# A change to a kernel

A Trainium2 kernel in raw Bass. Each change is traced through the code before it is run; then its result is given, and at the end why.

## The inputs

From the reference program:

~~~python
D_MODEL = 1024
BATCH = 1
SEQ = 2048
DEPTH = 2
DEC_BATCH = 8
DEC_SEQ = 1
PAST_LEN = 16384
PAGE_SIZE = 128
MIX_WIDTH = D_MODEL
GLA_WIDTH = MIX_WIDTH // 2
RET_WIDTH = MIX_WIDTH - GLA_WIDTH
GLA_HEADS = 4
GLA_DV = GLA_WIDTH // GLA_HEADS
GLA_DK = GLA_DV // 2
GLA_RANK = 16
GLA_GATE_TAU = 16.0
RET_HEADS = 4
RET_DV = RET_WIDTH // RET_HEADS
RET_DK = RET_DV // 2
IN_COLS = (2 * GLA_HEADS * GLA_DK + 2 * GLA_WIDTH + GLA_RANK
           + 2 * RET_HEADS * RET_DK + 2 * RET_WIDTH)
CHUNK = 64
ROPE_BASE = 10000.0
EPS = 1e-6
GN_EPS = 1e-5
kernel_name = 'hymba_gla_retnet_hybrid_step'
F32 = jnp.float32
_drawn_inputs = setup_inputs
def setup_inputs(seed: int = 0) -> dict:
    key = jax.random.key(seed)
    ks = jax.random.split(key, 14)
    nrm = jax.random.normal
    return {
        'x_prompt': nrm(ks[0], (BATCH, SEQ, D_MODEL), F32),
        'x_sample': nrm(ks[1], (DEC_BATCH, DEC_SEQ, D_MODEL), F32),
        'state_gla': nrm(ks[2], (DEPTH, DEC_BATCH, GLA_HEADS, GLA_DK, GLA_DV), F32),
        'state_ret': nrm(ks[3], (DEPTH, DEC_BATCH, RET_HEADS, RET_DK, RET_DV), F32),
        'norm_w': 1.0 + 0.05 * nrm(ks[4], (DEPTH, D_MODEL), F32),
        'w_in': nrm(ks[5], (DEPTH, D_MODEL, IN_COLS), F32) * D_MODEL ** -0.5,
        'gla_w2': nrm(ks[6], (DEPTH, GLA_RANK, GLA_HEADS * GLA_DK), F32) * GLA_RANK ** -0.5,
        'gla_b': 0.1 * nrm(ks[7], (DEPTH, GLA_HEADS * GLA_DK), F32),
        'gla_norm_w': 1.0 + 0.05 * nrm(ks[8], (DEPTH, GLA_DV), F32),
        'ret_norm_w': 1.0 + 0.05 * nrm(ks[9], (DEPTH, RET_WIDTH), F32),
        'ret_norm_b': 0.02 * nrm(ks[10], (DEPTH, RET_WIDTH), F32),
        'w_out': nrm(ks[11], (DEPTH, MIX_WIDTH, D_MODEL), F32) * MIX_WIDTH ** -0.5,
        'final_norm_w': 1.0 + 0.05 * nrm(ks[12], (D_MODEL,), F32),
    }
def setup_inputs(seed=0):
    import zlib
    import numpy as np
    out = dict(_drawn_inputs(seed))
    spreads = {}
    factors = {'ret_norm_b': 5.104}
    for name, (base, spread) in spreads.items():
        noise = np.random.default_rng([zlib.crc32(name.encode()), seed]).standard_normal(out[name].shape)
        drawn = base * np.exp(spread * noise) if base else spread * noise
        out[name] = __import__('jax').numpy.asarray(drawn.astype(out[name].dtype))
    for name, factor in factors.items():
        out[name] = (out[name] * factor).astype(out[name].dtype)
    return out
~~~

## The kernel

This version passes the check below. Parts that the changes do not touch are left out, as marked.

~~~python
import itertools
from contextlib import ExitStack
import numpy as np
import concourse.bass as bass
from concourse import mybir
D, SEQ, DEPTH, DECB, PAST = 1024, 2048, 2, 8, 16384
HEADS, DK, DV, RANK = 4, 64, 128, 16
EPS, GN_EPS, TAU, ROPE_BASE = 1e-6, 1e-5, 16.0, 10000.0
TOK = 128
BLK = 512
TPB = BLK // TOK
NBLK = SEQ // BLK
KT = D // 128
GATE = KT * RANK
SLOTS = 33
RING = 3
AHEAD = 2
# ... lines 18 to 24 left out
V_SV, V_SN, V_SO = (13, 21), (16, 22), (17, 23)
# ... lines 26 to 29 left out
class Count:
    def __init__(self, sem, per, base=0):
        self.sem, self.per, self.base = sem, per, base
    def at(self, n, k):
        return n * self.per + (self.base + k)
def build(nc, d):
# ... lines 36 to 38 left out
    with ctx:
        def sb(name, shape, dt=f32):
            return ctx.enter_context(nc.sbuf_tensor(name, shape, dt))
        def sem(name):
            return ctx.enter_context(nc.semaphore(name))
# ... lines 44 to 46 left out
        xn = sb("xn", [128, TPB, D])
# ... lines 48 to 83 left out
        xvar = sb("xvar", [128, TPB])
        xrs = sb("xrs", [128, TPB])
        yrs = sb("yrs", [128, TPB])
        ident = sb("ident", [128, 128])
        keep = sb("keep", [128, BLK // 2])
        nb = sb("nb", [128, 2, 2, TPB])
        gmask = sb("gmask", [128, TOK], u8)
        rmask = sb("rmask", [128, HEADS * TOK])
        kdec = sb("kdec", [128, HEADS])
        qdec = sb("qdec", [128, 2, TOK])
        small = sb("small", [128, 16])
# ... lines 95 to 100 left out
        bias_row = sb("bias_row", [128, 1])
        gsum = sb("gsum", [128, 128])
# ... lines 103 to 109 left out
        xs, xsn = sb("xs", [128, 256]), sb("xsn", [128, 256])
        hs = sb("hs", [128, KT, 32])
        ms = sb("ms", [128, KT, 32])
# ... lines 113 to 122 left out
        sbn, sagg = sb("sbn", [128, 6]), sb("sagg", [128, 2])
        smsq, sms, svar, srs = sb("smsq", [128, 1]), sb("sms", [128, 2]), sb("svar", [128, 1]), sb("srs", [128, 1])
        bank = [ctx.enter_context(nc.psum_tensor(f"bank{i}", [128, 512], f32)) for i in range(8)]
# ... lines 126 to 137 stand in the diff
        gate_x = Count(sem("gate_x"), 2)
        kn_ps, kn_sb = Count(sem("kn_ps"), 4), Count(sem("kn_sb"), 4)
        att_ps, o_ps, st_ps, mt_ps = (Count(sem(n), 8) for n in ("att_ps", "o_ps", "st_ps", "mt_ps"))
        ht_ps = Count(sem("ht_ps"), 8)
        lr_sb, gate_l, ex_sb, em_sb = Count(sem("lr_sb"), 1), Count(sem("gate_l"), 6), Count(sem("ex_sb"), 2), Count(sem("em_sb"), 2)
        scan_sb, nb_sb = Count(sem("scan_sb"), 2), Count(sem("nb_sb"), 2)
        k_raw, v_sb, g_tanh, o_sb = Count(sem("k_raw"), 2), Count(sem("v_sb"), 8), Count(sem("g_tanh"), 8), Count(sem("o_sb"), 8)
        m_aff, mhi_sb, hhi_sb, h_sb = Count(sem("m_aff"), 4), Count(sem("mhi_sb"), 8), Count(sem("hhi_sb"), 8), Count(sem("h_sb"), 8)
        la_sb, q_raw, rope_st, qk_gla = Count(sem("la_sb"), 2), Count(sem("q_raw"), 2), Count(sem("rope_st"), 16), Count(sem("qk_gla"), 4)
        att_sb, sret_sb = Count(sem("att_sb"), 8), Count(sem("sret_sb"), 4)
# ... lines 148 to 155 stand in the diff
        v_out, v_in = sem("v_out"), Count(sem("v_in"), 128)
        xs_t, lrs_ps, lrs_sb, zt_ps, gx_ps, xsum_ps = (Count(sem(n), k) for n, k in (("xs_t", 1), ("lrs_ps", 1), ("lrs_sb", 1), ("zt_ps", 4), ("gx_ps", 1), ("xsum_ps", 1)))
        so_ps, od_sb, ot_ps = Count(sem("so_ps"), 2), Count(sem("od_sb"), 2), Count(sem("ot_ps"), 2)
        z_sb, zt_sb, gl_s, al_s, tg_s = (Count(sem(n), k) for n, k in (("z_sb", 6), ("zt_sb", 4), ("gl_s", 3), ("al_s", 1), ("tg_s", 2)))
# ... lines 160 to 166 left out
        def stage(h):
            i = buffer(h)
            if i < STAGED:
                return w_stage[:, i, :]
            return ss_row[:, 512 * (i - STAGED):512 * (i - STAGED) + 512] if i < STAGED + 4 else v_row[:, 512 * (i - STAGED - 4):512 * (i - STAGED - 4) + 512]
        def used(j):
            return j // (SLOTS - 1) * SLOTS + j % (SLOTS - 1) + 2 + RING
# ... lines 174 to 176 left out
        def load_half(act, h):
            if h >= DEPTH * NBLK * HALVES:
                return
            before = [p for p in range(max(0, h - STAGES), h) if buffer(p) == buffer(h)]
            if before:
                act.wait_ge(lo_done, before[-1] + 1)
                if in_decode(before[-1]):
                    act.wait_ge(slot_used, used(before[-1] // 2 // 2 * 2 + 1))
            elif h >= STAGES:
# ... lines 186 to 196 stand in the diff
            nc.scalar.activation(w_hi[:, h // 2 % RING, c], stage(h), ACT.Copy).then_inc(hi_done, 1)
        def split_lo(pool, h):
            if h >= DEPTH * NBLK * HALVES:
                return
            pool.wait_ge(hi_done, h + 1)
            r, c = h // 2 % RING, slice(512 * (h % 2), 512 * (h % 2) + 512)
            pool.tensor_tensor(w_lo[:, r, c], stage(h), w_hi[:, r, c].bitcast(f32), ALU.subtract).then_inc(lo_done, 1)
# ... lines 204 to 206 left out
        def wait_bank(eng, n, u, j):
            if j < 3:
                eng.wait_ge(proj.sem, proj.at(n, 3 * u + j + 1))
            else:
                eng.wait_ge(slot_used, n * SLOTS + (4 * u + 5 + RING))
        def tile_stats(vec, buf, t, halves=(0, 1)):
            for s in halves:
                i = vec.bn_stats(xbn[:, t, 6 * s:6 * s + 6], buf[:, t, 512 * s:512 * s + 512])
            return i
        def mean_square(vec, count, n):
# ... lines 217 to 224 left out
            vec.scalar_tensor_tensor(xvar[:, :], xms[:, :], EPS, xagg[:, :, 1], ALU.add, ALU.add).then_inc(count.sem, 1)
        def tile_mean_square(vec, s, t):
            vec.wait_ge(s, 4 * t + 1)
            apart()
            vec.bn_aggr(xagg[:, t, :], xbn[:, t, :]).then_inc(s, 1)
            vec.wait_ge(s, 4 * t + 2)
# ... lines 231 to 242 stand in the diff
        def next_norm(vec, m):
            vec.wait_ge(rstd_x.sem, rstd_x.at(m, 1))
            for t in range(TPB):
                i = vec.tensor_scalar(xn[:, t, :], xn[:, t, :], xrs[:, t:t + 1], None, ALU.mult)
            i.then_inc(xn_sb.sem, 1)
        def next_hi(act, m, k):
# ... lines 249 to 251 left out
            h4 = xn[:, :, 128 * k:128 * k + 128]
# ... lines 253 to 255 left out
        def next_lo(vec, m, k):
            vec.wait_ge(hhi_sb.sem, hhi_sb.at(m, k + 1))
# ... lines 258 to 269 stand in the diff
        @block.sync
        def _(sp):
            def window(n, w):
                sp.wait_ge(slot_used, n * SLOTS + (w + RING))
            def load_next(m, t):
# ... lines 275 to 277 left out
                c = m % NBLK * BLK + t * TOK
                sp.dma_start(xn[:, t, :], src[c:c + TOK, :]).then_inc(x_in.sem if m > 0 else x_first[t], 16)
            def load_nw(m):
                sp.dma_start(nw[:, :], d["nw_all"][m, :, :]).then_inc(nw_in.sem, 16)
            def store_out(n, t):
# ... lines 283 to 287 left out
                else:
                    sp.wait_ge(yn_sb.sem, yn_sb.at(b, t + 1))
                    sp.dma_start(d["y_prompt"][rows, :], yn[:, t, :]).then_inc(stored.sem, 16)
            def load_par(l):
                sp.dma_start(par[:, :], d["par"][l, :, :]).then_inc(par_in, 16)
                sp.dma_start(w2b[:, :], d["w2b"][l, :, :]).then_inc(par_in, 16)
                sp.dma_start(wg[:, :, :], d["wg"][l, :, :, :]).then_inc(par_in, 16)
# ... lines 295 to 307 left out
                        r = 32 * (2 * p + hh)
                        sp.dma_start(v_b[p][64 * hh:64 * hh + 64, :, :], d["v_s"][2 * l + g, r:r + DECB, :].unsqueeze(0).to_broadcast([64, DECB, DV])).then_inc(v_in.sem, 16)
# ... lines 310 to 319 stand in the diff
                    sp.wait_ge(rope_st.sem, rope_st.at(n - 1, 16))
                sp.dma_start(rope[:, :, :], d["rope"][b, :, :, :]).then_inc(rope_in.sem, 16)
                for w in range(20):
# ... lines 323 to 326 left out
                    if w == 3 and n < LAST:
                        sp.wait_ge(ht_ps.sem, ht_ps.at(n, 8))
                        sp.wait_ge(hlo_sb.sem, hlo_sb.at(n, 8))
# ... lines 330 to 333 left out
                    if b == 1:
                        if w == 3:
                            sp.wait_ge(lo_done, n * HALVES)
# ... lines 337 to 361 left out
                for t in range(TPB):
                    window(n, 25 + t)
                    sp.dma_start(y_t[:, t, :], src[b * BLK + t * TOK:b * BLK + t * TOK + TOK, :]).then_inc(res_in.sem, 16)
# ... lines 365 to 381 left out
            for t in range(TPB - 1):
                sp.wait_ge(ya_sb, t + 1)
                sp.dma_start(d["y_prompt"][first_row + TOK * t:first_row + TOK * t + TOK, :], yn[:, t, :]).then_inc(last_out, 16)
            sp.wait_ge(last_sb, 1)
            sp.dma_start(d["y_prompt"][first_row + 3 * TOK:first_row + 4 * TOK, 512:1024], yn[:, 3, 512:1024]).then_inc(last_out, 16)
# ... lines 387 to 392 left out
        def _(pool):
# ... lines 394 to 398 left out
            for c, (s, credit) in enumerate(((slot_used, RING), (stored.sem, 16), (y_add.sem, 8), (st_saved, 32))):
                pool.memset(tmp[:, 0, c:c + 1], 0.0).then_inc(s, credit)
            pool.wait_ge(sets, 5)
            def rsqrt(dst, src, s):
                pool.tensor_tensor(dst, src, half[0:dst.shape[0], 0:dst.shape[-1]], ALU.pow).then_inc(s, 1)
            def final_weight(t, c):
                pool.tensor_tensor(yn[:, t, c], y_t[:, t, c], fin_w[:, c], ALU.mult).then_inc(yw_sb, 1)
            def last_rows():
# ... lines 407 to 411 left out
                for t in range(TPB):
                    if t < TPB - 1:
                        pool.wait_ge(y_add.sem, y_add.at(LAST, 4 + t + 1))
# ... lines 415 to 425 stand in the diff
                    for w in range(SLOTS):
                        if w > 0:
                            split_lo(pool, n * HALVES + 2 * (w + AHEAD - 1))
                            split_lo(pool, n * HALVES + 2 * (w + AHEAD - 1) + 1)
                        if w == 16 and n % NBLK == 2:
                            pool.wait_ge(s_v.sem, s_v.at(l, V_NV))
                            rsqrt(srs[:, :], svar[:, :], s_p.sem)
                        for g, first in ((0, 10), (1, 22)):
                            t = w - first
                            if 0 <= t < TPB:
                                pool.wait_ge(ostat.sem, ostat.at(n, 3 * (t + 1) if g == 0 else 12 + 4 * (t + 1)))
                                rsqrt(rstd[:, t % 2, :], var[:, t % 2, :], rstd_o.sem)
                        if w == 19 and n < LAST:
                            pool.wait_ge(xstat.sem, xstat.at(n + 1, 4))
                            rsqrt(xrs[:, :], xvar[:, :], rstd_x.sem)
                        if w in (15, 20) and kind == 1:
                            pool.wait_ge(s_v.sem, s_v.at(l, V_SV[w // 20]))
                            rsqrt(ors[:, :], ovar[:, :], s_p.sem)
                        if 15 <= w < 19:
# ... lines 445 to 447 left out
                                pool.tensor_tensor(m_lo[:, g:g + 4, TOK * t:TOK * t + TOK], tmp[:, t % 2, :].rearrange("p (h n) -> p h n", h=4),
                                                   m_hi[:, g:g + 4, TOK * t:TOK * t + TOK].bitcast(f32), ALU.subtract).then_inc(mlo_sb.sem, 1)
                    if l == DEPTH - 1 and n < LAST:
                        pool.wait_ge(ystat.sem, ystat.at(n % NBLK, 4))
                        rsqrt(yrs[:, :], xvar[:, :], rstd_y.sem)
                blocks(l, body)
# ... lines 454 to 468 stand in the diff
                        pe.wait_ge(hlo_sb.sem, hlo_sb.at(n, 8))
                        if n == 0:
                            sample_transposed(l)
                        if kind == 0:
                            pe.wait_ge(par_in, l * 48 + 48)
                        for k in range(KT):
                            for hf in range(2):
                                r = slice(64 * hf + 32 * (k % 2), 64 * hf + 32 * (k % 2) + 32)
                                i = pe.matmul(ATT[r, 0:256].rearrange("p (t n) -> p t n", t=2), wg[:, k, :], xn[:, 2 * hf:2 * hf + 2, 128 * k:128 * k + 128], start=(k < 2), stop=(k >= 6))
                        i.then_inc(slot_used, 1)
                        if kind == 0:
                            pe.wait_ge(s_v.sem, s_v.at(l, V_H))
                            for k in range(KT):
                                i = pe.matmul(X[0:32, 128:136], wg[:, k, :], hs[:, k, 0:8], start=(k == 0), stop=(k == KT - 1))
                            i.then_inc(lrs_ps.sem, 1)
# ... lines 484 to 488 left out
                    def products(u, s, q):
                        r = (n * HALVES // 2 + 4 * u + s) % RING
                        for kk in range(2):
                            k = 2 * s + kk
                            if u >= 6:
                                k = (k + 4) % 8
                            a_hi, a_lo = (m_hi, m_lo) if u >= 6 else (h_hi, h_lo)
                            if u in (1, 4, 6, 7):
                                cols = slice(512 * kk, 512 * kk + 512)
                                tile = slice(TOK * q, TOK * q + TOK)
                                prods = [(a_hi[:, k, tile], w_hi[:, r, cols]), (a_hi[:, k, tile], w_lo[:, r, cols]), (a_lo[:, k, tile], w_hi[:, r, cols])]
                            else:
                                cols = slice(512 * kk + 128 * q, 512 * kk + 128 * q + 128)
                                prods = [(w_hi[:, r, cols], a_hi[:, k, :]), (w_hi[:, r, cols], a_lo[:, k, :]), (w_lo[:, r, cols], a_hi[:, k, :])]
                            for c, (x, y) in enumerate(prods):
                                i = pe.matmul(P[q][:, :], x, y, start=(s == 0 and kk == 0 and c == 0), stop=(s == 3 and kk == 1 and c == 2),
                                              skip_group_check=True)
                        return i
                    def last_slots():
                        pe.wait_ge(lo_done, DEPTH * NBLK * HALVES)
                        for q in range(4):
                            i = products(7, 2, q)
# ... lines 511 to 516 stand in the diff
                        for q in range(4):
                            if s == 0:
                                free_bank(u, q)
                            if u == 6 and s == 2:
                                pe.wait_ge(mlo_sb.sem, mlo_sb.at(n, 4 + q + 1))
                            i = products(u, s, q)
                            if q < 3 and s == 3:
                                i.then_inc(proj.sem, 1)
                        if kind == 0 and u < 6 and s % 2 == 1:
                            if s == 1:
                                free_sample_bank(u)
                            for k in range(2 * s - 2, 2 * s + 2):
                                for c in range(4):
                                    i = pe.matmul((ST if Z_BANK[u] == "S" else X)[32 * c:32 * c + 32, 0:128], hs[:, k, :], stage(first - 2 * s + k)[:, 128 * c:128 * c + 128],
# ... lines 531 to 541 left out
                        i.then_inc(slot_used, 1)
# ... lines 543 to 553 left out
                    def z_transposed(dst, u):
                        pe.wait_ge(z_sb.sem, z_sb.at(l, u + 1))
                        pe.transpose(dst, z_u, ident[:, :]).then_inc(zt_ps.sem, 1)
# ... lines 557 to 573 left out
                    def sample_work(w):
                        if kind == 0:
                            if w == 2:
                                pe.wait_ge(lrs_sb.sem, lrs_sb.at(l, 1))
                                for q in range(2):
                                    i = pe.matmul(X[:, 144 + 8 * q:152 + 8 * q], w2b[0:32, 128 * q:128 * q + 128], lr_s[:, :], start=True, stop=True)
                                i.then_inc(gx_ps.sem, 1)
                            if w == 6:
                                z_transposed(X[:, 256:384], 0)
                            if w == 13:
                                pe.wait_ge(o_sb.sem, o_sb.at(n, 4))
                                z_transposed(ATT[:, 0:128], 2)
                            if w == 17:
                                pe.wait_ge(zt_sb.sem, zt_sb.at(l, 2))
                                z_transposed(ATT[:, 0:128], 3)
                            if w == 25:
                                pe.wait_ge(o_sb.sem, o_sb.at(n, 8))
                                z_transposed(ATT[:, 0:128], 5)
                        if kind == 1:
                            if w == 11:
                                sample_outputs(0)
                            if w == 17:
                                sample_outputs(1)
                            if w == 18:
                                sample_outputs_t(0)
                            if w == 22:
                                sample_outputs_t(1)
                        if n % NBLK == 2 and w == 13:
                            sample_sum(l + 1)
# ... lines 603 to 685 left out
                    def mixed_t(g, t):
                        pe.wait_ge(normed.sem, normed.at(n, 4 * g + t + 1))
                        dst = X if g == 0 or t % 2 == 0 else ST
# ... lines 689 to 700 left out
                                pe.wait_ge(s_v.sem, s_v.at(l, V_SO[1]))
                        else:
                            pe.wait_ge(mix_sb.sem, mix_sb.at(n, 4 + t - 1))
# ... lines 704 to 720 stand in the diff
                            for p in range(2):
                                for hf, dst in ((0, ATT), (1, OB)):
                                    r = slice(64 * hf, 64 * hf + 64)
                                    i = pe.matmul(dst[:, 256 * p:256 * p + 256], w2b[r, 128 * p:128 * p + 128], lr_t[r, :], start=True, stop=True)
# ... lines 725 to 728 left out
                        for g, first in ((0, 8), (1, 20)):
                            t = w - first
# ... lines 731 to 742 left out
                        if 27 <= w < 31 and n < LAST:
                            for k in (2 * (w - 27), 2 * (w - 27) + 1):
# ... lines 745 to 750 left out
                                next_transpose(pe, n + 1, k)
                        if w == 31 and n % NBLK == NBLK - 1 and l < DEPTH - 1:
                            pe.wait_ge(mix_sb.sem, mix_sb.at(n, 8))
                            sample_transposed(l + 1)
                        sample_work(w)
                blocks(l, body)
# ... lines 757 to 769 stand in the diff
                        u = Z_READ.index(w)
                        if u in (2, 3, 5):
                            act.wait_ge(zt_ps.sem, zt_ps.at(l, {2: 1, 3: 2, 5: 3}[u]))
                        elif u == 4:
                            act.wait_ge(v_out, l * 32 + 16)
                        act.wait_ge(slot_used, n * SLOTS + (w + RING))
                        dst = z_v if u in (1, 4) else z_u
                        nc.scalar.activation(dst, (ST if Z_BANK[u] == "S" else X)[:, 0:128], ACT.Copy).then_inc(z_sb.sem, 1)
                    def sample_work(w):
                        if kind == 1 and w in (12, 18):
                            act.wait_ge(so_ps.sem, so_ps.at(l, 1 + w // 18))
                            if w == 12:
                                act.wait_ge(v_out, l * 32 + 32)
                            nc.scalar.activation(o_d[:, w // 18, :], (X, ST)[w // 18][:, :], ACT.Copy).then_inc(od_sb.sem, 1)
                        if kind != 0:
                            return
                        if w == 2:
                            act.wait_ge(lrs_ps.sem, lrs_ps.at(l, 1))
                            nc.scalar.activation(lr_s[0:RANK, :], X[0:RANK, 128:136], ACT.Copy).then_inc(lrs_sb.sem, 1)
                        if w == 3:
                            act.wait_ge(gx_ps.sem, gx_ps.at(l, 1))
                            nc.scalar.activation(gt[:, :], X[:, 144:160], ACT.Abs).then_inc(gl_s.sem, 1)
                            act.wait_ge(gl_s.sem, gl_s.at(l, 1))
                            nc.scalar.activation(gt[:, :], gt[:, :], ACT.Exp, scale=-1.0).then_inc(gl_s.sem, 1)
                            act.wait_ge(gl_s.sem, gl_s.at(l, 2))
                            nc.scalar.activation(gt[:, :], gt[:, :], ACT.Ln, bias=1.0).then_inc(gl_s.sem, 1)
                        if w in (7, 14, 18, 26):
                            c = (7, 14, 18, 26).index(w)
                            act.wait_ge(zt_ps.sem, zt_ps.at(l, c + 1))
                            nc.scalar.activation(z_t[:, 4 * c:4 * c + 4, :], (X[:, 256:384] if c == 0 else ATT[:, 0:128]).rearrange("p (a b) -> p a b", b=32)[:, :, 0:8],
                                                 ACT.Copy).then_inc(zt_sb.sem, 1)
                        if w == 7:
                            act.wait_ge(s_v.sem, s_v.at(l, V_LA))
                            nc.scalar.activation(al[:, :], al[:, :], ACT.Exp, scale=1.0 / TAU).then_inc(al_s.sem, 1)
                        if w == 27:
                            act.wait_ge(zt_sb.sem, zt_sb.at(l, 4))
                            for g in range(2):
# ... lines 807 to 815 stand in the diff
                                wait_bank(act, n, 0, 2 + q)
                                nc.scalar.activation(k_t[:, q, :], P[2 + q][:, :], ACT.Copy).then_inc(k_raw.sem, 1)
# ... lines 818 to 833 left out
                        if w in (26, 27):
                            for t in (2 * (w - 26), 2 * (w - 26) + 1):
                                act.wait_ge(mix_sb.sem, mix_sb.at(n, 4 + t + 1))
                                nc.scalar.activation(m_hi[:, 0:4, TOK * t:TOK * t + TOK], tmp[:, t % 2, :].rearrange("p (h n) -> p h n", h=HEADS), ACT.Copy).then_inc(mhi_sb.sem, 1)
                        for h in (2 * (w + AHEAD - 1), 2 * (w + AHEAD - 1) + 1) if w > 0 else ():
# ... lines 839 to 845 stand in the diff
                                act.wait_ge(gate_l.sem, gate_l.at(n, 3 * hf + 1))
                                nc.scalar.activation(tmp[:, hf, :], tmp[:, hf, :], ACT.Exp, scale=-1.0).then_inc(gate_l.sem, 1)
                                act.wait_ge(gate_l.sem, gate_l.at(n, 3 * hf + 2))
                                nc.scalar.activation(tmp[:, hf, :], tmp[:, hf, :], ACT.Ln, bias=1.0).then_inc(gate_l.sem, 1)
                        if w in (5, 6):
                            p = 6 - w
                            act.wait_ge(nb_sb.sem, nb_sb.at(n, 2))
                            if p == 0 and n > NBLK * (DEPTH - 1):
                                act.wait_ge(yn_sb.sem, yn_sb.at((n - 1) % NBLK, 4))
                            for sgn in range(2):
                                for t in range(TPB):
                                    c = slice(TOK * t, TOK * t + TOK)
                                    i = nc.scalar.activation(ex[:, p, sgn, c], la[:, p, c], ACT.Exp, scale=(1.0 - 2.0 * sgn) / TAU, bias=nb[:, p, sgn, t:t + 1])
                            i.then_inc(ex_sb.sem, 1)
                            nc.scalar.activation(em[:, :, p, 0], la[:, p, MID:BLK:TOK], ACT.Exp, scale=1.0 / TAU).then_inc(em_sb.sem, 1)
# ... lines 861 to 872 left out
                        if 14 <= w < 18:
                            t = w - 14
                            act.wait_ge(mt_ps.sem, mt_ps.at(n, t + 1))
                            if t >= 2:
                                act.wait_ge(mlo_sb.sem, mlo_sb.at(n, t - 1))
# ... lines 878 to 881 left out
                        if 15 <= w < 19:
                            t = w - 15
                            act.wait_ge(mix_sb.sem, mix_sb.at(n, t + 1))
                            nc.scalar.activation(m_hi[:, 4:8, TOK * t:TOK * t + TOK], tmp[:, t % 2, :].rearrange("p (h n) -> p h n", h=4), ACT.Copy).then_inc(mhi_sb.sem, 1)
# ... lines 886 to 889 left out
            first_row = (NBLK - 1) * BLK + 3 * TOK
# ... lines 891 to 894 left out
                nc.scalar.activation(yn[:, t, c], yn[:, t, c], ACT.Copy, scale=yrs[:, t:t + 1]).then_inc(ya_sb, 1)
            act.wait_ge(ya_sb, 4)
# ... lines 897 to 905 stand in the diff
                step(vec.bn_stats(sbn[:, :], xs[:, :]))
                vec.wait_ge(s_v.sem, s_v.at(l, V_X1 + 1 - V_LAST))
# ... lines 908 to 913 left out
            def sample_mean(l):
                vec.wait_ge(xsum_ps.sem, xsum_ps.at(l, 1))
                step(vec.tensor_scalar(svar[:, :], (ATT if l > 0 else ST)[:, 0:1], EPS, None, ALU.add))
            def sample_norm(l):
                vec.wait_ge(s_p.sem, s_p.at(l, 0))
                step(vec.tensor_scalar(xsn[:, :], xs[:, :], srs[:, :], None, ALU.mult))
                if l < DEPTH:
                    step(vec.memset(spare[:, 30:31], 0.0))
                else:
# ... lines 923 to 938 stand in the diff
                        vec.wait_ge(s_v.sem, s_v.at(l, k))
                    def sample_start(l):
# ... lines 941 to 994 left out
                    def sample_moments(g):
                        first = V_SV[g] - 3 + (g == 0)
# ... lines 997 to 1021 left out
                    def sample_affine(g):
                        vec.wait_ge(ot_ps.sem, ot_ps.at(l, g + 1))
                        src = (ATT, X)[g][:, :].rearrange("p (i a j r) -> p i a j r", i=2, a=2, j=4)
                        dst = o_s[:, 32 * g:32 * g + 32].rearrange("p (i h a j) -> p i h a j", i=2, h=2, a=2)
# ... lines 1026 to 1044 left out
                    def sample_residual(u):
                        vec.wait_ge(slot_used, n * SLOTS + (4 * (6 + u) + 5 + RING))
                        c = slice(128 * u, 128 * u + 128)
                        step(vec.tensor_tensor(xs[:, c], OB[:, 0:128], xs[:, c], ALU.add))
                    def sample_work(w):
# ... lines 1050 to 1087 left out
                    def keys(g):
                        for hf, src in ((0, X), (1, ATT)):
                            vec.wait_ge(kn_ps.sem, kn_ps.at(n, 2 * g + hf + 1))
                            dst = k_n[:, 2 * hf:2 * hf + 2, :]
                            if g == 0:
                                vec.tensor_tensor(dst.rearrange("p t (h n) -> p t h n", h=HEADS), src[:, :].rearrange("p (t h n) -> p t h n", t=2, h=HEADS),
                                                  kdec[:, :].unsqueeze(1).unsqueeze(3).to_broadcast([128, 2, HEADS, DK]), ALU.mult).then_inc(kn_sb.sem, 1)
                            else:
                                vec.tensor_copy(dst, src[:, :].rearrange("p (t n) -> p t n", t=2)).then_inc(kn_sb.sem, 1)
# ... lines 1097 to 1132 left out
                    def stats(g, t):
                        z, base = t % 2, 3 * t if g == 0 else 12 + 4 * t
# ... lines 1135 to 1138 left out
                        vec.wait_ge(ostat.sem, ostat.at(n, base + 1))
# ... lines 1140 to 1143 left out
                        vec.wait_ge(ostat.sem, ostat.at(n, base + 2))
                        if g == 0:
                            vec.tensor_scalar(var[:, z, :], agg[:, z, :, 1], GN_EPS, None, ALU.add).then_inc(ostat.sem, 1)
                        else:
                            vec.tensor_tensor(msq[:, z, :], agg[:, z, :, 0], agg[:, z, :, 0], ALU.mult).then_inc(ostat.sem, 1)
                            vec.wait_ge(ostat.sem, ostat.at(n, base + 3))
                            vec.scalar_tensor_tensor(var[:, z, :], msq[:, z, :], EPS, agg[:, z, :, 1], ALU.add, ALU.add).then_inc(ostat.sem, 1)
                    def norm(g, t):
                        z = t % 2
                        vec.wait_ge(rstd_o.sem, rstd_o.at(n, 4 * g + t + 1))
# ... lines 1154 to 1164 left out
                    def mixed(g, t):
                        gate = g_t[:, :, TOK * t:TOK * t + TOK]
                        dst = tmp[:, t % 2, :].rearrange("p (h n) -> p h n", h=HEADS)
                        if g == 0:
# ... lines 1169 to 1171 left out
                            vec.tensor_tensor(dst, dst, gate, ALU.mult).then_inc(mix_sb.sem, 1)
                        else:
# ... lines 1174 to 1176 left out
                            vec.wait_ge(mlo_sb.sem, mlo_sb.at(n, 4 + t - 1 if t >= 2 else 4))
                            src = (X if t % 2 == 0 else ST)[:, :].rearrange("p (h n) -> p h n", h=HEADS)
                            vec.scalar_tensor_tensor(dst, src, parh[:, 0:1], gate, ALU.mult, ALU.mult).then_inc(mix_sb.sem, 1)
                    def mixed_rest(t):
                        dst = tmp[:, t % 2, :].rearrange("p (h n) -> p h n", h=HEADS)
                        tile = slice(TOK * t, TOK * t + TOK)
                        vec.wait_ge(mhi_sb.sem, mhi_sb.at(n, 4 + t + 1))
                        vec.tensor_tensor(m_lo[:, 0:4, tile], dst, m_hi[:, 0:4, tile].bitcast(f32), ALU.subtract).then_inc(mlo_sb.sem, 1)
                    def rotate():
                        for p in range(2):
# ... lines 1187 to 1189 left out
                            elif p == 0:
                                vec.wait_ge(yn_sb.sem, yn_sb.at((n - 1) % NBLK, 4))
                            q4 = [a.rearrange("p (t n) -> p t n", t=TPB) for a in (q_t[:, p, :], P[p][:, :])]
                            vec.tensor_tensor(q4[0], q4[1], qdec[:, p, :].unsqueeze(1).to_broadcast([128, TPB, TOK]), ALU.mult).then_inc(q_raw.sem, 1)
# ... lines 1194 to 1213 left out
                    if n == 0:
                        sample_start(l)
# ... lines 1216 to 1223 stand in the diff
                                                     tmp[:, hf, :].rearrange("p (a n) -> p a n", a=2), ALU.min, ALU.subtract).then_inc(la_sb.sem, 1)
                            vec.wait_ge(la_sb.sem, la_sb.at(n, hf + 1))
                            for p in range(2):
                                i = vec.tensor_tensor_scan(half_la[:, p, :], keep[:, :], half_la[:, p, :], 0.0, ALU.mult, ALU.add)
                            i.then_inc(scan_sb.sem, 1)
                            vec.wait_ge(scan_sb.sem, scan_sb.at(n, hf + 1))
                            for sgn in range(2):
                                i = vec.tensor_scalar(nb[:, :, sgn, 2 * hf:2 * hf + 2], la[:, :, 256 * hf + MID:256 * hf + 256:TOK], (2.0 * sgn - 1.0) / TAU, None, ALU.mult)
# ... lines 1232 to 1293 left out
                    for q in range(4):
                        wait_bank(vec, n, 7, q)
                        vec.tensor_tensor(y_t[:, q, 512:1024], P[q][:, :], y_t[:, q, 512:1024], ALU.add).then_inc(y_add.sem, 1)
                        if n == LAST:
                            vec.wait_ge(y_add.sem, y_add.at(n, 4 + q + 1))
                            tile_stats(vec, y_t, q, (1,)).then_inc(last_st, 1)
# ... lines 1300 to 1309 left out
                    elif l == DEPTH - 1:
                        vec.wait_ge(y_add.sem, y_add.at(n, 8))
                        tile_stats(vec, y_t, TPB - 1, (1,)).then_inc(ystat.sem, 1)
                        mean_square(vec, ystat, n % NBLK)
                        vec.wait_ge(rstd_y.sem, rstd_y.at(n % NBLK, 1))
                        vec.wait_ge(fin_in.sem, fin_in.at(n % NBLK, 16))
                        for t in range(TPB):
                            vec.scalar_tensor_tensor(yn[:, t, :], y_t[:, t, :], yrs[:, t:t + 1], fin_w[:, :], ALU.mult, ALU.mult).then_inc(yn_sb.sem, 1)
# ... lines 1318 to 1320 left out
def rotary_tables():
    row = np.arange(128) % 64
# ... lines 1323 to 1334 left out
    qdec = np.stack([gamma[2 * p + head][:, None] ** (np.arange(TOK) + 1.0)[None, :] for p in range(2)], axis=1).astype(np.float32)
    small = np.zeros((128, 16), np.float32)
# ... lines 1337 to 1343 left out
def kernel(x_prompt, x_sample, state_gla, state_ret, norm_w, w_in, gla_w2, gla_b,
# ... lines 1345 to 1375 left out
    bias_row = np.zeros((128, 1), np.float32)
    bias_row[RANK] = bias_row[64 + RANK] = 1.0
# ... lines 1378 to 1380 left out
    rope, qdec, small, gamma = rotary_tables()
    s_, t_ = np.arange(TOK)[:, None], np.arange(TOK)[None, :]
    keep = np.broadcast_to((np.arange(BLK // 2) % TOK != 0).astype(np.float32), (128, BLK // 2))
    rmask = np.stack([(s_ <= t_) * gamma[h] ** -(s_ + 1.0) * DK ** -0.5 for h in range(HEADS)], axis=1).reshape(128, 512).astype(np.float32)
    kdec = (gamma[None, :] ** (TOK - 1.0 - np.arange(TOK))[:, None] * DK ** -0.5).astype(np.float32)
    lane = np.arange(128)
    gsum = (0.25 * (lane[:, None] % 32 == lane[None, :] % 32)).astype(np.float32)
# ... lines 1388 to 1391 left out
    ins = dict(
        x_prompt=f["x_prompt"].reshape(SEQ, D), x_sample=by_group(f["x_sample"]),
        state_gla=state_in(f["state_gla"], np.arange(64)), state_ret=state_in(f["state_ret"], perm),
        w_slots=slots, par=par, nw_all=nw_all, w2b=w2b, wg=wg, bias_row=bias_row, rope=rope, small=small, keep=keep, rmask=rmask, kdec=kdec, qdec=qdec,
        ident=np.eye(128, dtype=np.float32), gsum=gsum, fin4=by_group(np.broadcast_to(f["final_norm_w"], (DECB, D))),
# ... lines 1397 to 1421 left out
~~~

## The check

Each version is built for the chip and then run in the instruction-level simulator with its race detector on. The run must end, and the outputs must be finite and agree with the reference within bounds. A version can fail by a data race, a semaphore race, a deadlock, NaN or inf, wrong values, a read of memory that it has not written, or a refusal by the build. The simulator fills memory that was never written with NaN and refuses most reads of bytes that still belong to an earlier tile. The race detector takes semaphore waits and drains, with what follows from them, as order. Queue order serves between TensorE's matmuls and transposes, except in the row-tile case below; on another engine it does not order a compute instruction's write after an earlier compute instruction's read, whatever the distance. It also counts as data races, when nothing orders them, two engines on one PSUM bank and 32-partition quadrant, reads included; two matmuls from different row tiles of one tiling mode into one bank and quadrant; and two Pool instructions in which different Q7 cores both read or both write the same 16 partitions, the cores being counted from each operand's start partition. A wait on an engine's compute instruction covers its earlier compute instructions. Most reads of SBUF or PSUM bytes last written under another tensor's name are refused, padding included.

## Change 1, to the kernel above

~~~diff
--- before.py
+++ after.py
@@ -126,12 +126,13 @@
         P, ATT, OB, ST, X = bank[0:4], bank[4], bank[5], bank[6], bank[7]
         SC = (ATT[:, 0:256], OB[:, 0:256])
         OUT = (ATT[:, 256:512], OB[:, 256:512])
-        w_loaded = [sem(f"w_loaded{r}") for r in range(RING)]
+        w_loaded = [sem(f"w_loaded{r}") for r in range(2 * AHEAD)]
         hi_done, lo_done, slot_used = sem("hi_done"), sem("lo_done"), sem("slot_used")
         const_in, par_in, sets = sem("const_in"), sem("par_in"), sem("sets")
         x_in, nw_in, rope_in, res_in, fin_in = (
             Count(sem(n), k, base) for n, k, base in (("x_in", 64, -64), ("nw_in", 16, 0), ("rope_in", 16, 0), ("res_in", 64, 0), ("fin_in", 16, 0)))
         x_first = [sem(f"x_first{t}") for t in range(TPB)]
+        first_in, first_st, first_rs, first_xn = sem("first_in"), sem("first_st"), sem("first_rs"), sem("first_xn")
         stored = Count(sem("stored"), 64, base=16)
         state_in, state_out, st_saved = sem("state_in"), sem("state_out"), sem("st_saved")
         proj = Count(sem("proj"), 24)
@@ -148,8 +149,8 @@
         sgla_sb, cc_sb = Count(sem("sgla_sb"), 9), Count(sem("cc_sb"), 1)
         ostat, normed, g_silu = Count(sem("ostat"), 28), Count(sem("normed"), 8), Count(sem("g_silu"), 8)
         mix_sb, y_add, hlo_sb = Count(sem("mix_sb"), 8), Count(sem("y_add"), 8, base=8), Count(sem("hlo_sb"), 8)
-        xstat, xn_sb, ystat, yn_sb = Count(sem("xstat"), 4), Count(sem("xn_sb"), 1), Count(sem("ystat"), 4), Count(sem("yn_sb"), 4)
-        rstd_o, rstd_x, rstd_y, mlo_sb = Count(sem("rstd_o"), 8), Count(sem("rstd_x"), 1), Count(sem("rstd_y"), 1), Count(sem("mlo_sb"), 8)
+        xstat, xn_sb, ystat, yn_sb = Count(sem("xstat"), 4, base=-4), Count(sem("xn_sb"), 1, base=-1), Count(sem("ystat"), 4), Count(sem("yn_sb"), 4)
+        rstd_o, rstd_x, rstd_y, mlo_sb = Count(sem("rstd_o"), 8), Count(sem("rstd_x"), 1, base=-1), Count(sem("rstd_y"), 1), Count(sem("mlo_sb"), 8)
         ya_sb, yw_sb, last_st, last_rs, last_sb, last_out = (sem(n) for n in ("ya_sb", "yw_sb", "last_st", "last_rs", "last_sb", "last_out"))
         s_v = Count(sem("s_v"), V_LAST, base=V_LAST - V_X1)
         s_p = Count(sem("s_p"), 3, base=1)
@@ -186,11 +187,11 @@
                 act.wait_ge(state_out, h // HALVES // NBLK * 64 + 64)
                 act.wait_ge(so_ps.sem, so_ps.at(h // HALVES // NBLK, 2))
             row = h // HALVES // NBLK * (SLOTS - 1) + h % HALVES // 2
-            act.dma_start(stage(h), d["w_slots"][row, :, 512 * (h % 2):512 * (h % 2) + 512]).then_inc(w_loaded[h % RING], 16)
+            act.dma_start(stage(h), d["w_slots"][row, :, 512 * (h % 2):512 * (h % 2) + 512]).then_inc(w_loaded[h % (2 * AHEAD)], 16)
         def split_hi(act, h):
             if h >= DEPTH * NBLK * HALVES:
                 return
-            act.wait_ge(w_loaded[h % RING], (h // RING + 1) * 16)
+            act.wait_ge(w_loaded[h % (2 * AHEAD)], (h // (2 * AHEAD) + 1) * 16)
             if h % 2 == 0 and h // 2 >= RING:
                 act.wait_ge(slot_used, used(h // 2 - RING))
             c = slice(512 * (h % 2), 512 * (h % 2) + 512)
@@ -231,12 +232,12 @@
             vec.tensor_tensor(xms[:, t:t + 1], xagg[:, t, 0:1], xagg[:, t, 0:1], ALU.mult).then_inc(s, 1)
             vec.wait_ge(s, 4 * t + 3)
             vec.scalar_tensor_tensor(xvar[:, t:t + 1], xms[:, t:t + 1], EPS, xagg[:, t, 1:2], ALU.add, ALU.add).then_inc(s, 1)
-        def next_stats(vec, m, first=False):
-            if not first:
-                vec.wait_ge(x_in.sem, x_in.at(m, 64))
+        def first_norm(vec, t):
+            vec.wait_ge(first_rs, t + 1)
+            vec.tensor_scalar(xn[:, t, :], xn[:, t, :], xrs[:, t:t + 1], None, ALU.mult).then_inc(first_xn, 1)
+        def next_stats(vec, m):
+            vec.wait_ge(x_in.sem, x_in.at(m, 64))
             for t in range(TPB):
-                if first:
-                    vec.wait_ge(x_first[t], 16)
                 i = tile_stats(vec, xn, t)
             i.then_inc(xstat.sem, 1)
             mean_square(vec, xstat, m)
@@ -258,12 +259,14 @@
             p4 = [a[:, k, :].rearrange("p (t n) -> p t n", t=TPB) for a in (h_lo, h_hi)]
             vec.tensor_tensor(p4[0], xn[:, :, 128 * k:128 * k + 128], p4[1].bitcast(f32), ALU.subtract).then_inc(hlo_sb.sem, 1)
         def next_transpose(pe, m, k):
-            if k == 0:
+            if k == 0 and m > 0:
                 pe.wait_ge(xn_sb.sem, xn_sb.at(m, 1))
             dst = X if k % 2 == 0 else ATT
             if k >= 2:
                 pe.wait_ge(h_sb.sem, h_sb.at(m, k - 1))
             for t in range(TPB):
+                if k == 0 and m == 0:
+                    pe.wait_ge(first_xn, t + 1)
                 i = pe.transpose(dst[:, TOK * t:TOK * t + TOK], xn[:, t, 128 * k:128 * k + 128], ident[:, :])
             i.then_inc(ht_ps.sem, 1)
         block = ctx.enter_context(nc.Block())
@@ -310,10 +313,12 @@
             for t in range(TPB):
                 load_next(0, t)
             load_nw(0)
-            for dst, name in ((ident, "ident"), (xs, "x_sample"), (keep, "keep"), (rmask, "rmask"), (kdec, "kdec"), (qdec, "qdec"),
-                              (small, "small"), (gsum, "gsum"), (bias_row, "bias_row")):
+            for dst, name in ((ident, "ident"), (xs, "x_sample"), (gsum, "gsum")):
+                sp.dma_start(dst[:], d[name]).then_inc(first_in, 16)
+            sp.wait_ge(x_first[TPB - 1], 16)
+            load_par(0)
+            for dst, name in ((bias_row, "bias_row"), (keep, "keep"), (small, "small"), (rmask, "rmask"), (kdec, "kdec"), (qdec, "qdec")):
                 sp.dma_start(dst[:], d[name]).then_inc(const_in, 16)
-            load_par(0)
             for n in range(DEPTH * NBLK):
                 l, b = n // NBLK, n % NBLK
                 if n > 0:
@@ -415,11 +420,14 @@
                         final_weight(t, slice(512, 1024))
                     pool.wait_ge(last_st, 4 * t + 4)
                     rsqrt(yrs[:, t:t + 1], xvar[:, t:t + 1], last_rs)
-            pool.wait_ge(xstat.sem, xstat.at(0, 4))
-            rsqrt(xrs[:, :], xvar[:, :], rstd_x.sem)
+            for t in range(TPB):
+                pool.wait_ge(first_st, 4 * t + 4)
+                rsqrt(xrs[:, t:t + 1], xvar[:, t:t + 1], first_rs)
+            for h in range(2):
+                split_lo(pool, h)
             pool.wait_ge(s_v.sem, s_v.at(0, V_NV - V_LAST))
             rsqrt(srs[:, :], svar[:, :], s_p.sem)
-            for h in range(2 * AHEAD):
+            for h in range(2, 2 * AHEAD):
                 split_lo(pool, h)
             for l in range(DEPTH):
                 def body(l, n, kind):
@@ -454,15 +462,15 @@
             last_rows()
         @block.tensor
         def _(pe):
-            pe.wait_ge(const_in, 144)
+            pe.wait_ge(first_in, 48)
             def sample_sum(l):
                 pe.wait_ge(s_v.sem, s_v.at(l, V_MS - V_LAST))
                 if l > 0:
                     pe.wait_ge(o_sb.sem, o_sb.at((l - 1) * NBLK + 2, 4))
                 pe.matmul((ATT if l > 0 else ST)[:, 0:2], gsum[:, :], sms[:, :], start=True, stop=True).then_inc(xsum_ps.sem, 1)
+            for k in range(2):
+                next_transpose(pe, 0, k)
             sample_sum(0)
-            for k in range(KT):
-                next_transpose(pe, 0, k)
             for l in range(DEPTH):
                 def body(l, n, kind):
                     def hT_slot0():
@@ -511,6 +519,15 @@
                             if q == 3:
                                 i.then_inc(slot_used, 1)
                             products(7, 3, q).then_inc(slot_used if q == 3 else proj.sem, 1)
+                    def first_slot():
+                        pe.wait_ge(lo_done, 2)
+                        pe.wait_ge(hlo_sb.sem, hlo_sb.at(0, 2))
+                        for q in range(4):
+                            i = products(0, 0, q)
+                            if q < 3:
+                                next_transpose(pe, 0, 2 * q + 2)
+                                next_transpose(pe, 0, 2 * q + 3)
+                        i.then_inc(slot_used, 1)
                     def unit_slot(u, s):
                         first = n * HALVES + 2 * (4 * u + s)
                         pe.wait_ge(lo_done, first + 2)
@@ -704,17 +721,21 @@
                         for h in range(HEADS):
                             i = pe.transpose(dst[:, 128 * h:128 * h + 128], o_n[:, t, 128 * h:128 * h + 128], ident[:, :])
                         i.then_inc(mt_ps.sem, 1)
-                    hT_slot0()
-                    sample_work(0)
+                    if n > 0:
+                        hT_slot0()
                     for w in range(1, SLOTS):
                         u, s = (w - 1) // 4, (w - 1) % 4
+                        if n == 0 and w == 1:
+                            first_slot()
+                            hT_slot0()
+                            continue
                         if n == LAST and w == SLOTS - 2:
                             last_slots()
                             break
                         if u == 6 and s == 0:
                             pe.wait_ge(mlo_sb.sem, mlo_sb.at(n, 4))
                         unit_slot(u, s)
-                        if w == 1:
+                        if w == (1 if n > 0 else 2):
                             pe.wait_ge(lr_sb.sem, lr_sb.at(n, 1))
                             if kind == 2:
                                 pe.wait_ge(s_v.sem, s_v.at(l, V_X1))
@@ -757,13 +778,16 @@
         @block.scalar
         def _(act):
             act.wait_ge(sets, 5)
-            load_half(act, 0)
-            load_half(act, 1)
+            act.wait_ge(x_first[1], 16)
             for h in range(2 * AHEAD):
-                split_hi(act, h)
-                load_half(act, h + 2)
+                load_half(act, h)
             for k in range(KT):
+                if k % 2 == 0 and k < 4:
+                    split_hi(act, k)
+                    split_hi(act, k + 1)
                 next_hi(act, 0, k)
+            for h in range(2):
+                load_half(act, 2 * AHEAD + h)
             for l in range(DEPTH):
                 def body(l, n, kind):
                     def z_out(w):
@@ -807,9 +831,9 @@
                                 nc.scalar.activation(sg_s[:, 32 * g:32 * g + 32].rearrange("p (a b) -> p a b", b=8), z_t[:, 4 + 8 * g:8 + 8 * g, :],
                                                      ACT.Tanh, scale=0.5).then_inc(tg_s.sem, 1)
                     for w in range(SLOTS):
-                        if w == 1:
-                            act.wait_ge(slot_used, n * SLOTS + (1 + RING))
-                            act.wait_ge(const_in, 144)
+                        if w == (1 if n > 0 else 2):
+                            act.wait_ge(slot_used, n * SLOTS + (1 if n > 0 else 2) + RING)
+                            act.wait_ge(const_in, 96)
                             nc.scalar.activation(lr_t, ATT[:, 0:256], ACT.Identity, bias=bias_row[:, :]).then_inc(lr_sb.sem, 1)
                         if w == 5:
                             for q in range(2):
@@ -839,7 +863,7 @@
                             split_hi(act, n * HALVES + h)
                             load_half(act, n * HALVES + h + 2)
                         sample_work(w)
-                        if w == 2:
+                        if w == (2 if n > 0 else 3):
                             for hf, src in ((0, ATT), (1, OB)):
                                 act.wait_ge(gate_x.sem, gate_x.at(n, hf + 1))
                                 nc.scalar.activation(tmp[:, hf, :], src[:, :], ACT.Abs).then_inc(gate_l.sem, 1)
@@ -897,9 +921,14 @@
             act.dma_start(d["y_prompt"][first_row:first_row + TOK, 0:512], yn[:, 3, 0:512]).then_inc(last_out, 16)
         @block.vector
         def _(vec):
-            next_stats(vec, 0, first=True)
-            vec.wait_ge(const_in, 144)
             vec.wait_ge(sets, 5)
+            for t in range(TPB):
+                vec.wait_ge(x_first[t], 16)
+                tile_stats(vec, xn, t).then_inc(first_st, 1)
+                tile_mean_square(vec, first_st, t)
+                if t > 0:
+                    first_norm(vec, t - 1)
+            first_norm(vec, TPB - 1)
             def step(i):
                 i.then_inc(s_v.sem, 1)
             def sample_stats(l):
@@ -923,16 +952,19 @@
                     vec.wait_ge(s_v.sem, s_v.at(l, -1))
                     vec.wait_ge(fin4_in, 16)
                     step(vec.tensor_tensor(xsn[:, :], xsn[:, :], fin4, ALU.mult))
-            vec.tensor_scalar(gmask[:, :], rmask[:, 0:TOK], 0.0, None, ALU.is_gt)
             for a in (hs, ms):
                 vec.tensor_copy(a[:, :, 8:32], spare[:, 31:32].unsqueeze(2).to_broadcast([128, KT, 24]))
             vec.tensor_copy(sms[:, 1:2], spare[:, 31:32])
+            vec.wait_ge(first_in, 48)
             sample_stats(0)
-            next_norm(vec, 0)
-            sample_mean(0)
-            sample_norm(0)
             for k in range(KT):
                 next_lo(vec, 0, k)
+                if k == 1:
+                    sample_mean(0)
+                if k == 3:
+                    sample_norm(0)
+            vec.wait_ge(const_in, 96)
+            vec.tensor_scalar(gmask[:, :], rmask[:, 0:TOK], 0.0, None, ALU.is_gt)
             for l in range(DEPTH):
                 def body(l, n, kind):
                     def done(k):
@@ -1216,8 +1248,8 @@
                     for w in range(1, SLOTS):
                         if kind == 0 and w == 2:
                             clear_states()
-                        if w in (3, 4):
-                            hf = w - 3
+                        if w in ((3, 4) if n > 0 else (4, 5)):
+                            hf = w - (3 if n > 0 else 4)
                             vec.wait_ge(gate_l.sem, gate_l.at(n, 3 * hf + 3))
                             half_la = la[:, :, 256 * hf:256 * hf + 256]
                             vec.scalar_tensor_tensor(half_la, (ATT, OB)[hf][:, :].rearrange("p (a n) -> p a n", a=2), 0.0,
~~~

### Trace

1. Hunks in order.
- `w_loaded`: 3 to 4 semaphores; new `first_in`, `first_st`, `first_rs`, `first_xn`.
- `xstat` gets base -4; `xn_sb` and `rstd_x` base -1.
- `load_half` and `split_hi` index `h % (2 * AHEAD)`.
- `first_norm` is new; `next_stats` loses `first`.
- `next_transpose` waits `first_xn` per tile for m=0.
- SP splits the constants into 3 (`first_in`) and 6 (`const_in`), with `load_par(0)` between.
- Pool: four column rsqrts, two `split_lo`, srs, two `split_lo`.
- PE: transposes 0 and 1, `sample_sum`, then `first_slot` interleaves products with transposes 2 to 7; `hT_slot0` follows it; gate logits of n=0 move to w=2.
- ACT: four loads first, lr_t at w=2, gate chain at w=3 for n=0.
- DVE: per-tile norm, sample steps inside the `next_lo` loop, `gmask` later, la halves at w=4,5 for n=0.

2. Weight semaphores. Can two loads be in flight on one? Loads 0..3 use indices 0..3. Load 4 (index 0) is issued after the k loop, where `split_hi(act, 0)` waited for 16. Then at w=1: split 4 waits index 0 for (4//4+1)*16 = 32, load 6 goes to index 2, whose load 2 was waited for by split 2. In steady state load h+2 follows split h, so its predecessor h-2 was waited for. The last loads keep that spacing. Each count has one meaning. The load sequence is still 0..5 before the body, then 6, 7 at w=1.

3. Shifted counts. `xstat.at(1,1)` = 4+1-4 = 1, the first increment from `next_stats(1)`; `at(1,4)` = 4. Pool at n=0, w=19 waits for 4 and raises `rstd_x` to 1 = `at(1,1)`. `xn_sb.at(1,1)` = 1. At m=7: 28, 7, 7, after seven rounds. m=0 no longer touches them, and its waits go to the first_* semaphores.

4. DVE start. Tile t: `tile_stats` gives `first_st` 4t+1, `tile_mean_square` waits 4t+1, 4t+2, 4t+3 and ends at 4t+4. Pool waits 4t+4, writes `xrs[:, t:t+1]`, and `first_rs` becomes t+1. `first_norm(t)` waits for that, so its overwrite of xn[:, t] comes after the bn_stats reads through Pool, not merely by queue order. For t=3 the trailing call waits 4. The Trainium skill says a same-engine read-after-write on Vector needs a semaphore; every link here has one. `apart()` is left out, so what it touches cannot be checked; DVE now passes `sets` before it. `half` was already used before any constant wait.

5. Constants. ident, xs, gsum: 48. The other six: 96. PE waits 48 before its first transpose, DVE 48 before `sample_stats`, 96 before `gmask`, which reads rmask. ACT waits 96 before reading bias_row. Does PE need any of the six? The printed PE operands are ident, gsum, wg and w2b; the last two are covered by `par_in`, 48. `par_in` still counts three DMAs per layer. Any other `const_in` wait would be in an unshown line.

6. Is there a cycle at start? DVE norms tiles with Pool alone; PE transposes k=0 into X, k=1 into ATT. ACT needs only `sets` and `x_first[1]`, then loads, splits 0 and 1, next_hi(0), next_hi(1). Meanwhile DVE runs `sample_stats`, so PE's `sample_sum(0)` gets V_MS without help from later PE work. DVE does lo 0, lo 1, then `sample_mean` waits `xsum_ps`, already ahead on PE. Pool does split_lo 0, 1 (hi_done 2), then srs, then 2, 3. `first_slot` needs lo_done 2 and hlo 2: both met. `products(0,0,0)`, then transpose 2 waits h_sb 1, transpose 3 waits 2; ACT splits 2, 3 (only loads needed) and runs next_hi(2), (3). After lo 3 DVE waits `s_p.at(0,0)` = 1, which Pool raises after DVE's own `sample_mean`, issued before lo 2. q=1 issues 4, 5; q=2 issues 6, 7; q=3 none. All eight are issued, and hlo reaches 8 for `hT_slot0`. No cycle.

7. `first_slot` operands. r=0, k=0 and 1, w halves 0 and 1 are complete at lo_done 2. hlo 2 follows the hhi wait, so h_hi is covered too. P banks 0..3 have no earlier writer, so the missing `free_bank` at n=0 loses no reader. `start` falls on kk=0, c=0, one group per bank. The interleaved transposes target X and ATT, other banks. sample_mean reads ST while PE writes P, X and ATT: no shared bank. In `hT_slot0` ATT is overwritten after hlo 8, which covers ACT's last evacuation.

8. slot_used at n=0. The credit is 3. first_slot makes 4, hT_slot0 5, unit(0,1) 6, unit(0,2) 7. Old order was gates 4, unit(0,0) 5. `used(0)` = 5 remains late enough, `used(1)` = 6 exact. ACT's lr_t waits 2+3 = 5: the low-rank matmul is done. window(0,4) = 7 covers the xn reads of `hT_slot0`. Which threshold consumers sit in unshown lines is unknown. From count 2 on both orders have completed the same slots; only the logits, formerly before unit(0,1), now lie before unit(0,2). lr_t's backing bytes are in left-out lines.

9. Skipped by `continue`: w=1 had the logits (moved) and `sample_work(1)`, with no printed branch. `sample_work(0)` has none either. The remaining w tests printed start at 8 and 27; lines 725 to 728 are unseen.

10. Gates at n=0. ACT w=2: lr_t, later lr_s. PE w=2: unit(0,1), then lr_sb, logits into ATT and OB, then `gx` after lrs_sb. ACT w=3: sample_work's gx chain first, then gate_x 1, 2, both already produced. DVE w=4 waits gate_l 3, w=5 waits 6, la_sb and scan counts 1 and 2 unchanged. ACT w=5 evacuates k first, then waits nb_sb 2; DVE reaches hf=1 at the top of its w=5, needing only ACT's w=3. That closes without a cycle. Does ACT at w=1 block ahead of lr_t? split 4, 5 need only loads; if load 6 or 7 had to wait for `used(1)` = 6, PE reaches 6 before asking for lr_sb.

11. gmask and the hs, ms and sms copies. gmask is on DVE before any body read, and later DVE waits on its own steps cover it. `spare` is set by `sets`. The sms copy precedes the s_v steps that PE waits on.

12. Weighing. No fault was found. The riskiest new access is `first_norm` overwriting xn after the stats reads and before the per-tile transposes; `vec.wait_ge(first_rs, t + 1)` and `pe.wait_ge(first_xn, t + 1)` close it. What remains is unseen: lr_t's storage and waits keyed to early slot counts. The forecast is a pass.

Verdict before the run: it passes the check (chance of passing: 77 in 100).

### Result

The version passed the check. It also gave the right result on a Trainium2 chip.

## Why change 1 passed

A near version failed with a semaphore race:

~~~text
SemaphoreRace: Activation (I-11675) waits for semaphore $100 w_loaded0 >= 16, which can be met by Activation (I-11670) (incremented it to 16) and also by Activation (I-11673) (incremented it to 32): on hardware the wait may pass after either.
~~~

From that version to this one:

~~~diff
--- before.py
+++ after.py
@@ -127,5 +127,5 @@
         SC = (ATT[:, 0:256], OB[:, 0:256])
         OUT = (ATT[:, 256:512], OB[:, 256:512])
-        w_loaded = [sem(f"w_loaded{r}") for r in range(RING)]
+        w_loaded = [sem(f"w_loaded{r}") for r in range(2 * AHEAD)]
         hi_done, lo_done, slot_used = sem("hi_done"), sem("lo_done"), sem("slot_used")
         const_in, par_in, sets = sem("const_in"), sem("par_in"), sem("sets")
@@ -188,9 +188,9 @@
                 act.wait_ge(so_ps.sem, so_ps.at(h // HALVES // NBLK, 2))
             row = h // HALVES // NBLK * (SLOTS - 1) + h % HALVES // 2
-            act.dma_start(stage(h), d["w_slots"][row, :, 512 * (h % 2):512 * (h % 2) + 512]).then_inc(w_loaded[h % RING], 16)
+            act.dma_start(stage(h), d["w_slots"][row, :, 512 * (h % 2):512 * (h % 2) + 512]).then_inc(w_loaded[h % (2 * AHEAD)], 16)
         def split_hi(act, h):
             if h >= DEPTH * NBLK * HALVES:
                 return
-            act.wait_ge(w_loaded[h % RING], (h // RING + 1) * 16)
+            act.wait_ge(w_loaded[h % (2 * AHEAD)], (h // (2 * AHEAD) + 1) * 16)
             if h % 2 == 0 and h // 2 >= RING:
                 act.wait_ge(slot_used, used(h // 2 - RING))
~~~

It could most easily have broken at the weight-load semaphores. The preamble now issues four loads, `for h in range(2 * AHEAD): load_half(act, h)`, before any `split_hi` waits. The line that keeps this right is `w_loaded = [sem(f"w_loaded{r}") for r in range(2 * AHEAD)]`, with index `h % (2 * AHEAD)` and target `(h // (2 * AHEAD) + 1) * 16`. Loads 0 to 3 each have their own semaphore. Load 4 reuses index 0 only after the k loop, in which `split_hi(act, 0)` waited for 16.

The near version kept `h % RING` with RING = 3. Loads 0 and 3 shared `w_loaded0`, and load 3 was issued before half 0's wait for 16. The message says just that: the wait can be met by the increment to 16 or the one to 32. The kernel before the change also had three semaphores, but issued load `h + 2` after `split_hi(act, h)`, so load 3 followed half 0's wait.

The rule, that one wait must not be able to pass after either of two increments, comes from the message. The Trainium skill agrees: two DMAs in flight on one semaphore can fill each other's count, so one semaphore is wanted per in-flight slot. The near version was not run on a chip as far as shown; this version was, with the right result.

The trace in hindsight. Step 2 decided it: it followed loads 0 to 3 on four indices, load 4 after half 0's wait, and the steady spacing, without spelling out that three semaphores would collide. Step 8's "From count 2 on" leaves out the credit of 3 that its other counts include: the two orders agree from a `slot_used` count of 5, and at 4 they differ. Step 4 left `apart()` open, step 5 any unprinted `const_in` wait, step 8 the storage of `lr_t` and unprinted slot thresholds, and step 9 some unprinted w tests; step 6 took it that `sample_sum(0)` needs no later PE work from partly unprinted code. The pass shows that none of these fails the check.

To carry over. When a change issues more DMA loads ahead of their first wait, count the loads in flight against the semaphores they rotate over, and check that each reuse is issued after the wait for the previous load on that semaphore, or is otherwise ordered after that load's increments.
